# A change to a kernel

A Trainium2 kernel in raw Bass. Each change is traced through the code before it is run; then its result is given, and at the end why.

## The inputs

From the reference program:

~~~python
D_MODEL = 1024
BATCH = 1
SEQ = 1024
DEPTH = 1
N_META = 16
HEAD_DIM = 64
ATTN_HEADS = 8
ATTN_WIDTH = ATTN_HEADS * HEAD_DIM
CONV_WIDTH = D_MODEL - ATTN_WIDTH
CONV_GROUPS = CONV_WIDTH // HEAD_DIM
CONV_K = 3
BLOCK_Q = 128
N_EXPERT_GROUPS = 4
EXPERTS_PER_GROUP = 8
N_EXPERTS = N_EXPERT_GROUPS * EXPERTS_PER_GROUP
TOP_K = 2
D_EXPERT = 512
EXPERT_BLOCK = 128
EPS = 1e-6
MASK_VALUE = -1e30
SPLIT_SIZES = (ATTN_WIDTH, ATTN_WIDTH, ATTN_WIDTH, ATTN_HEADS, CONV_WIDTH, CONV_WIDTH, CONV_WIDTH)
PROJ_COLS = sum(SPLIT_SIZES)
SPLIT_POINTS = tuple(int(p) for p in np.cumsum(SPLIT_SIZES)[:-1])
kernel_name = "hymba_fox_shortconv_hiermoe_block"
_drawn_inputs = setup_inputs
def setup_inputs(seed: int = 0) -> dict:
    key = jax.random.key(seed)
    ks = jax.random.split(key, 20)
    def nrm(k, shape, scale):
        return jax.random.normal(k, shape, jnp.float32) * scale
    return {
        "x": nrm(ks[0], (BATCH, SEQ, D_MODEL), 1.0),
        "meta_tokens": nrm(ks[1], (N_META, D_MODEL), 1.0),
        "norm_mix_g": 1.0 + nrm(ks[2], (DEPTH, D_MODEL), 0.02),
        "w_in": nrm(ks[3], (DEPTH, D_MODEL, PROJ_COLS), D_MODEL ** -0.5),
        "b_forget": jax.random.uniform(ks[4], (DEPTH, ATTN_HEADS), jnp.float32, 1.0, 5.0),
        "q_norm_g": 1.0 + nrm(ks[5], (DEPTH, HEAD_DIM), 0.02),
        "k_norm_g": 1.0 + nrm(ks[6], (DEPTH, HEAD_DIM), 0.02),
        "conv_w": nrm(ks[7], (DEPTH, CONV_K, CONV_WIDTH), CONV_K ** -0.5),
        "attn_out_g": 1.0 + nrm(ks[8], (DEPTH, ATTN_WIDTH), 0.02),
        "conv_out_g": 1.0 + nrm(ks[9], (DEPTH, CONV_WIDTH), 0.02),
        "w_out": nrm(ks[10], (DEPTH, D_MODEL, D_MODEL), D_MODEL ** -0.5),
        "norm_ffn_g": 1.0 + nrm(ks[11], (DEPTH, D_MODEL), 0.02),
        "w_router_group": nrm(ks[12], (DEPTH, D_MODEL, N_EXPERT_GROUPS), D_MODEL ** -0.5),
        "b_router_group": nrm(ks[13], (DEPTH, N_EXPERT_GROUPS), 0.01),
        "w_router_expert": nrm(ks[14], (DEPTH, D_MODEL, N_EXPERTS), D_MODEL ** -0.5),
        "b_router_expert": nrm(ks[15], (DEPTH, N_EXPERTS), 0.01),
        "w_gate": nrm(ks[16], (DEPTH, N_EXPERTS, D_MODEL, D_EXPERT), D_MODEL ** -0.5),
        "w_up": nrm(ks[17], (DEPTH, N_EXPERTS, D_MODEL, D_EXPERT), D_MODEL ** -0.5),
        "w_down": nrm(ks[18], (DEPTH, N_EXPERTS, D_EXPERT, D_MODEL), D_EXPERT ** -0.5),
    }
def setup_inputs(seed=0):
    import zlib
    import numpy as np
    out = dict(_drawn_inputs(seed))
    spreads = {}
    factors = {'q_norm_g': 3.452,
     'k_norm_g': 3.147,
     'attn_out_g': 3.227,
     'conv_out_g': 3.105,
     'norm_ffn_g': 2.898,
     'b_router_group': 6.689,
     'b_router_expert': 5.342}
    for name, (base, spread) in spreads.items():
        noise = np.random.default_rng([zlib.crc32(name.encode()), seed]).standard_normal(out[name].shape)
        drawn = base * np.exp(spread * noise) if base else spread * noise
        out[name] = __import__('jax').numpy.asarray(drawn.astype(out[name].dtype))
    for name, factor in factors.items():
        out[name] = (out[name] * factor).astype(out[name].dtype)
    return out
~~~

## The kernel

This version passes the check below. Parts that the changes do not touch are left out, as marked.

~~~python
import concourse.bass as bass
from concourse import mybir
from contextlib import ExitStack
F32 = mybir.dt.float32
# ... lines 5 to 10 stand in the diff
P = 128
D = 1024
KT = D // P
T = 1024
NT = T // P
META = 16
KEYS = T + META
KPAD = KEYS + META
H = 8
HD = 64
AW = H * HD
CW = D - AW
CT = CW // P
AUG = HD + 2
NG = 4
NE = 32
EG = NE // NG
F = 512
FT = F // P
EPS = 1e-6
NEG = -1e30
MAX_OVER = 2 * T // P - 1
COLS = NE + MAX_OVER + 3
# ... lines 34 to 38 left out
BASE = 16512
class Plan:
    def __init__(self, nc, at, end):
        self.nc, self.at, self.end = nc, at, end
    def __call__(self, name, shape, dt=F32):
        n = 1
        for s in shape[1:]:
            n *= s
        size = n * (2 if dt == BF16 else 4)
        t = self.nc.alloc_sbuf_tensor_at(name, list(shape), dt, offset=self.at)
        self.at += -(-size // 32) * 32
        assert self.at <= self.end, (name, self.at, self.end)
        return t
# ... lines 52 to 84 left out
def groups(i):
    blocks = list(range(i + 2))
# ... lines 87 to 96 left out
def build(nc, x, meta, g_mix, w_in, b_forget, gq, gk, conv_w, g_attn, g_conv, w_out, g_ffn,
          w_rg, b_rg, w_re, b_re, w_gate, w_up, w_down, out):
    ctx = ExitStack()
    with ctx:
        def sem(name):
            return ctx.enter_context(nc.semaphore(name))
        top = BASE + 212800
        small = Plan(nc, BASE, BASE + 20000)
        ident = small("ident", [P, P])
# ... lines 106 to 118 left out
        gconvT = small("gconvT", [P, CT])
        convwT = small("convwT", [P, 3, CT])
        bf_b = small("bf_b", [P, H])
        gqk_b = small("gqk_b", [P, 2, HD])
        br_c = small("br_c", [NG + NE, 1])
        stat = small("stat", [P, 2, H])
        ms = small("ms", [P, 4])
        negmax = small("negmax", [P, 2])
        rowsum = small("rowsum", [P, 2, H])
        lT = small("lT", [P, T])
        logits = small("logits", [P, NT, NG + NE])
        tokcode = small("tokcode", [P, NT])
        gates = small("gates", [P, 2, NT])
        eps_b = small("eps_b", [P, 1])
        one_b = small("one_b", [P, 1])
# ... lines 134 to 140 stand in the diff
        p = Plan(nc, A0, top)
        uT = p("uT", [P, KT, KEYS])
        ring_at = p.at
        win = p("win", [P, 3, KT, AW + H])
        conv = p("conv", [P, CT, T])
        v_at = p.at
        v = p("v", [P, NT + 1, AW])
        qT_at = p.at
        qT = p("qT", [P, H, T])
        kT = p("kT", [P, H, KPAD])
        kn_at = p.at
        c_ = Plan(nc, qT_at, kn_at)
        xin = c_("xin", [P, 2, D])
        hn = c_("hn", [P, 2, D])
        sqj = c_("sqj", [P, D])
# ... lines 156 to 193 left out
        oc = Plan(nc, ring_at, v_at)
        rowhot = oc("rowhot", [P, 2 * NT, P])
        colhot = oc("colhot", [P, 2 * NT, COLS])
        over = oc("over", [P, 2, NE])
        nover = oc("nover", [P, NE])
        cnt = oc("cnt", [P, NE])
        bcmp = oc("bcmp", [P, MAX_OVER + 3, NE])
        r8 = [oc(f"r8_{n}", [P, 2, NT]) for n in range(10)]
        r4 = [oc(f"r4_{n}", [P, NT, NG]) for n in range(2)]
        tabf = [oc(f"tabf_{n}", [P, COLS]) for n in range(3)]
        iotag = oc("iotag", [P, NG])
        w_ = Plan(nc, v_at, top)
# ... lines 206 to 224 stand in the diff
        ONE_BANK = NH - H - 1
        def pt_bank(n, no):
            return 6 if no % 2 == 0 or n >= ONE_BANK else 2
        big = ps[:, :, :].rearrange("p b n -> p (b n)")
        def buf(job, width, rows=P):
            at = 3 * 512 * side(job)
            return big[0:rows, at:at + width]
        dram_u2 = nc.dram_tensor("u2_rows", [T, D], F32).ap()
        dram_h1 = nc.dram_tensor("h1_rows", [T, D], F32).ap()
        ys = nc.dram_tensor("expert_rows", [2 * T, D], F32).ap()
# ... lines 235 to 270 left out
        rows_out = sem("u2_rows_out")
        h1_out = sem("h1_rows_out")
        gexp_ready = sem("gexp_ready")
        route_ready = sem("route_ready")
        gate_ask = sem("gate_ask")
        gate_exp = sem("gate_exp")
# ... lines 277 to 303 stand in the diff
            eng.wait_ge(used[side(job)], uses(job))
        toks = [NT] + list(range(NT))
        def rows(t):
# ... lines 307 to 312 stand in the diff
        def width(i):
            return KPAD if i == NT - 1 else META + P * (i + 1)
        def banks(i):
            return -(-width(i) // 512)
# ... lines 317 to 323 left out
        def _(sp):
            w_in_k = w_in.rearrange("(k p) c -> p k c", p=P)
            def load_x(n):
                t = toks[n]
                if n >= 2:
                    sp.wait_ge(hn_ready, n - 1)
                src = meta[:, :] if t == NT else x[P * t:P * (t + 1), :]
                sp.dma_start(xin[0:rows(t), n % 2, :], src).then_inc(x_in[n % 2], 16)
            def load_chunk(u):
                s = u % 3
                if u >= 3:
                    wait_made(sp, ("B", u - 3))
# ... lines 336 to 339 left out
                else:
                    col = (COL_V, AW, 0)[u - CT]
                    n = AW + H if col == COL_V else AW
                    sp.dma_start(win[:, s, :, 0:n], w_in_k[:, :, col:col + n]).then_inc(win_in[s], 16)
# ... lines 344 to 355 left out
            wait_made(sp, ("Q", NT - 1))
            sp.dma_start(wo[:, :, :], w_out.rearrange("(k p) c -> p k c", p=P)).then_inc(wo_in, 16)
            sp.dma_start(gffn_b[:, :], g_ffn.partition_broadcast(P)).then_inc(wo_in, 16)
            for i in range(NT):
                if i:
                    wait_used(sp, ("W", i - 1))
                sp.dma_start(xr[:, :], x[P * i:P * (i + 1), :]).then_inc(xr_in, 16)
            sp.wait_ge(pv_done, NH)
            def load_expert(e, s):
                sp.dma_start(wg[:, s, :, :], w_gate[e].rearrange("(k p) f -> p k f", p=P)).then_inc(wg_in[s], 16)
                sp.dma_start(wu[:, s, :, :], w_up[e].rearrange("(k p) f -> p k f", p=P)).then_inc(wu_in[s], 16)
                sp.dma_start(wd[:, s, :, :], w_down[e].rearrange("(k p) f -> p k f", p=P)).then_inc(wd_in[s], 16)
            load_expert(0, 0)
# ... lines 369 to 395 stand in the diff
            def then(ins):
                count[0] += 1
                ins.then_inc(pool_step, 1)
                pool.wait_ge(pool_step, count[0])
            for tile_, value in ((ident, 0.0), (identb, 0.0), (maskb, 0.0), (tri, 1.0), (tris, 1.0),
                                 (ones, 1.0), (sel, 0.0), (eps_b, EPS), (one_b, 1.0), (blockones, 0.0), (lf, 0.0), (fz, 0.0), (kn, 1.0), (qn, 1.0)):
                then(nc.gpsimd.memset(tile_[:], value))
            for tile_, op, fill in ((ident, ALU.not_equal, 1.0), (identb, ALU.not_equal, 1.0)):
# ... lines 404 to 434 left out
            pool.wait_ge(conv_done, CT)
            nc.gpsimd.memset(kT[:, :, KEYS:], 0.0).then_inc(consts, 1)
            for i in range(NT):
                wait_used(pool, ("W", i))
# ... lines 439 to 449 stand in the diff
                pool.wait_ge(idx_ready, s + 1)
                nc.gpsimd.indirect_dma_start(
                    out=xg[:, s, :], out_offset=None, in_=dram_u2[:, :],
# ... lines 453 to 484 stand in the diff
        def _(pe):
            mm = nc.tensor.matmul
            def start(job):
                if uses(job) > 1:
                    pe.wait_ge(used[side(job)], uses(job) - 1)
            def done(job, last):
                last.then_inc(made[side(job)], 1)
            def turn_x(t, n):
# ... lines 493 to 496 left out
                for k in range(KT):
                    last = nc.tensor.transpose(buf(job, KT * P)[:, P * k:P * k + r],
                                               hn[0:r, n % 2, P * k:P * (k + 1)], ident[0:r, 0:r])
# ... lines 500 to 503 left out
            def channels(kind, c):
# ... lines 505 to 507 left out
                n_chunk, size, at = (2, 512, META) if kind == "B" else (3, (T + 2) // 3, META - 2)
                for j in range(n_chunk):
                    for k in range(KT):
                        last = mm(ps[:, 3 * side(job) + j, 0:size], win[:, c % 3, k, P * sect:P * (sect + 1)],
                                  uT[:, k, at + size * j:at + size * (j + 1)], start=(k == 0), stop=(k == KT - 1))
                done(job, last)
            def conv_mean(c):
# ... lines 515 to 517 left out
                for j in range(2):
                    last = mm(ps[:, 3 * side(job) + j, :], blockones[:, :], ysq[:, 512 * j:512 * (j + 1)],
                              start=True, stop=True)
                done(job, last)
            def tokens(job, slot, n_chunk, size):
# ... lines 523 to 525 left out
                for j in range(n_chunk):
                    for k in range(KT):
                        last = mm(ps[0:rows(t), 3 * side(job) + j, 0:size], uT[:, k, a:b],
                                  win[:, slot, k, size * j:size * (j + 1)], start=(k == 0), stop=(k == KT - 1))
                done(job, last)
            def turn_heads(job, n):
# ... lines 532 to 534 left out
                src, at = (kn, toks.index(t)) if kind == "KT" else (qn, t)
                r = rows(t)
                for h in range(H):
                    last = nc.tensor.transpose(buf(job, H * P)[0:AUG, P * h:P * h + r], src[0:r, at % 2, h, :],
                                               ident[0:r, 0:r])
                done(job, last)
            def scores(n):
# ... lines 542 to 546 left out
                size = width(i) // banks(i)
# ... lines 548 to 550 left out
                at = META + P * i - size * b
                done(job, mm(ps[:, b0 + b, at:size], identb[:, :], maskb[:, 0:size - at], start=False, stop=True))
            def turn(n, g):
# ... lines 554 to 560 left out
                for m, j in enumerate(groups(heads[n][0])[g]):
                    at = max(0, META + P * (j - 1))
                    last = nc.tensor.transpose(ps[:, pt_bank(n, no), P * m:P * (m + 1)],
                                               probs[:, n % 2, at:at + P], ident[:, :])
                last.then_inc(pt_made, 1)
            def times_v(n, part, parts):
# ... lines 567 to 570 left out
                blocks = [(g, j) for g, js in enumerate(gs) for j in js]
                for g, j in blocks[len(blocks) * part // parts:len(blocks) * (part + 1) // parts]:
# ... lines 573 to 577 left out
                    last = mm(ps[a:a + HD, OB, P * (h // 2):P * (h // 2 + 1)], v[0:r, t, HD * h:HD * (h + 1)],
                              pT[0:r, n % 2, P * j:P * (j + 1)], start=(j == 0), stop=(j == i + 1))
                    if j == i + 1:
                        last.then_inc(pv_done, 1)
            def extra(kind, i):
# ... lines 583 to 585 left out
                if kind == "N":
                    pe.wait_ge(l2_ready, i + 1)
                    last = nc.tensor.transpose(ps[0:H, b0, 0:P], l2[:, :], ident[:, :])
                elif kind == "M":
# ... lines 590 to 592 left out
                    for c in range(CT):
                        last = mm(ps[:, b0, P * c:P * (c + 1)], sel[:, c, :], l2T[:, :], start=False,
                                  stop=(c == CT - 1))
                elif kind == "W":
# ... lines 597 to 600 left out
                    for j in range(2):
                        for k in range(KT):
                            lhs = aT[:, k, :] if k < CT else conv[:, k - CT, P * i:P * (i + 1)]
                            last = mm(ps[:, b0 + j, :], lhs, wo[:, k, 512 * j:512 * (j + 1)],
                                      start=(k == 0), stop=(k == KT - 1))
                elif kind == "U":
                    pe.wait_ge(u2_ready, i + 1)
                    for k in range(KT):
                        last = nc.tensor.transpose(buf(job, D)[:, P * k:P * (k + 1)], u2[:, P * k:P * (k + 1)],
                                                   ident[:, :])
                else:
                    wait_used(pe, ("U", i))
                    for k in range(KT):
                        last = mm(ps[0:NG + NE, b0, 0:P], wr[:, k, :], u2T[:, k, :], start=(k == 0),
# ... lines 615 to 652 left out
            wait_used(pe, ("KT", NT - 1))
# ... lines 654 to 677 left out
            for t in range(NT):
                last = nc.tensor.transpose(ps[:, 3 * side(job), (NG + NE) * t:(NG + NE) * (t + 1)],
                                           lT[0:NG + NE, P * t:P * (t + 1)], ident[0:NG + NE, 0:NG + NE])
            done(job, last)
# ... lines 682 to 685 left out
            mm(ps[:, b0, 0:NT * NE], tris[:, :], both[:, :, :].rearrange("p t e -> p (t e)"), start=True, stop=False)
            mm(ps[:, b0, 0:NT * NE], ones[:, :], prev[:, 0:NT, :].rearrange("p t e -> p (t e)"),
               start=False, stop=True)
            done(job, mm(ps[:, b0, NT * NE:(NT + 1) * NE], ones[:, :], prev[:, NT, :], start=True, stop=True))
            job = ("TABLE", 0)
            start(job)
            pe.wait_ge(gate_ask, 3)
            for m in range(2 * NT):
                last = mm(ps[:, 3 * side(job), 0:COLS], rowhot[:, m, :], colhot[:, m, :],
# ... lines 695 to 731 stand in the diff
            A = nc.scalar.activation
            def then(ins):
                count[0] += 1
                ins.then_inc(act_step, 1)
                act.wait_ge(act_step, count[0])
            def inv_root(dst, src, scale):
                then(A(dst, src, ACT.Ln, bias=eps_b[0:dst.shape[0], :], scale=scale))
                return A(dst, dst, ACT.Exp, scale=-0.5)
            nc.scalar.preload_act_table_set("natural_log_exp_and_others")
            act.wait_ge(consts, 1)
            for n, t in enumerate(toks):
# ... lines 743 to 747 left out
                inv_root(ms[0:r, n % 2:n % 2 + 1], ms[0:r, n % 2:n % 2 + 1], 1.0 / D).then_inc(rs_ready, 1)
            def conv_root(c):
# ... lines 750 to 753 left out
                A(rsb[:, :], buf(("R", c), T), ACT.Ln, bias=eps_b[:, :]).then_inc(used[side(("R", c))], 1)
                wait_used(act, ("R", c))
                count[0] -= 1
                A(rsb[:, :], rsb[:, :], ACT.Exp, scale=-0.5).then_inc(rsb_ready, 1)
            for c in range(CT):
# ... lines 759 to 763 left out
                A(csb[:, :].rearrange("p (j n) -> p j n", j=3), ps[:, b0:b0 + 3, 0:(T + 2) // 3],
                  ACT.Copy).then_inc(used[side(job)], 1)
# ... lines 766 to 769 left out
                A(ysq[:, :], conv[:, c, :], ACT.Square).then_inc(ysq_ready, 1)
            for n, t in enumerate(toks):
# ... lines 772 to 776 left out
                A(fz[0:r, t, :], ps[0:r, b0 + 1, AW - VC:VC], ACT.Copy).then_inc(used[side(job)], 1)
# ... lines 778 to 781 left out
            A(fe[:, :, :], fe[:, :, :], ACT.Ln, bias=one_b[:, :]).then_inc(fe_ready, 1)
            n = 0
            for job in JOBS:
                kind, t = job[0], job[1]
                if kind in ("K", "Q"):
# ... lines 787 to 790 left out
                    A(sq[0:r, :], ps[0:r, 3 * side(job), :], ACT.Square).then_inc(sq_ready, 1)
# ... lines 792 to 794 left out
                elif kind in ("KT", "QT"):
# ... lines 796 to 799 left out
                    dst = kT[0:AUG, :, slice(*u_cols(t))] if kind == "KT" else qT[0:AUG, :, P * t:P * (t + 1)]
                    A(dst, buf(job, H * P)[0:AUG, :].rearrange("p (h n) -> p h n", h=H)[:, :, 0:r],
                      ACT.Copy).then_inc(used[side(job)], 1)
            def evict(n):
                for g, js in enumerate(groups(heads[n][0])):
                    no = group_no(n, g)
                    if no % 2:
# ... lines 807 to 809 left out
                        A(pT[:, n % 2, P * js[0]:P * (js[-1] + 1)], ps[:, pt_bank(n, no), 0:P * len(js)],
                          ACT.Copy).then_inc(pt_out[1], 1)
            def extra(kind, i):
                if kind == "ASQ":
# ... lines 814 to 816 left out
                    A(asq[:, :], ot[:, :], ACT.Square).then_inc(asq_ready, 1)
                elif kind == "ARS":
# ... lines 819 to 822 left out
                    A(rsa[:, :], ps[:, 3 * side(job), :], ACT.Ln).then_inc(used[side(job)], 1)
                    wait_used(act, job)
                    A(rsa[:, :], rsa[:, :], ACT.Exp, scale=-0.5).then_inc(rsa_ready, 1)
                elif kind == "URS":
                    wait_used(act, ("W", i))
                    then(A(u2sq[:, :], h1b[:, :], ACT.Square, accum_out=ms[:, 2:3]))
                    inv_root(ms[:, 2:3], ms[:, 2:3], 1.0 / D).then_inc(u2rs_ready, 1)
                else:
# ... lines 831 to 834 left out
                    A(u2T[:, :, :].rearrange("p k n -> p (k n)"), buf(job, D), ACT.Copy).then_inc(used[side(job)], 1)
            extras = {1: "ASQ", 3: "ARS", 5: "URS", 6: "U"}
            for n, (i, h) in enumerate(heads):
# ... lines 838 to 840 left out
                if n >= 2:
                    last = len(groups(heads[n - 2][0])) - 1
                    act.wait_ge(pt_made, group_no(n - 2, last) + 1)
                job = ("S", i, h)
                A(probs[:, n % 2, 0:width(i)].rearrange("p (b n) -> p b n", b=banks(i)),
# ... lines 846 to 849 left out
            evict(NH - 1)
            for kind in ("ASQ", "ARS", "URS", "U"):
                extra(kind, NT - 1)
            act.wait_ge(gate_ask, 1)
# ... lines 854 to 877 stand in the diff
            V = nc.vector
            def then(ins):
                count[0] += 1
                ins.then_inc(dve_step, 1)
                dve.wait_ge(dve_step, count[0])
# ... lines 883 to 887 left out
            def take_turned(t):
# ... lines 889 to 891 left out
                V.tensor_tensor(uT[:, :, a:b], buf(job, KT * P).rearrange("p (k n) -> p k n", k=KT)[:, :, 0:r],
                                bc(gmixT[:, :], [P, KT, r]), ALU.mult).then_inc(used[side(job)], 1)
            for n, t in enumerate(toks):
# ... lines 895 to 898 left out
                V.tensor_scalar(hn[0:r, n % 2, :], xin[0:r, n % 2, :], ms[0:r, n % 2:n % 2 + 1], None,
                                ALU.mult).then_inc(hn_ready, 1)
# ... lines 901 to 905 left out
            def conv_norm(c):
                dve.wait_ge(rsb_ready, c + 1)
                V.scalar_tensor_tensor(conv[:, c, :], conv[:, c, :], gconvT[:, c:c + 1], rsb[:, :],
                                       ALU.mult, ALU.mult).then_inc(conv_done, 1)
            for c in range(CT):
# ... lines 911 to 914 left out
                V.tensor_tensor(uc[:, :].rearrange("p (j n) -> p j n", j=3), ps[:, b0:b0 + 3, 0:(T + 2) // 3],
                                csb[:, :].rearrange("p (j n) -> p j n", j=3), ALU.mult).then_inc(used[side(job)], 1)
# ... lines 917 to 923 left out
                V.tensor_tensor(y, y, buf(job, T), ALU.mult).then_inc(used[side(job)], 1)
# ... lines 925 to 931 left out
            V.scalar_tensor_tensor(fe[:, :, :], fz[:, :, :], -1.0, fz[:, :, :], ALU.mult, ALU.max).then_inc(f_ready, 1)
# ... lines 933 to 951 left out
            for kind, t in [j for j in JOBS if j[0] in ("K", "Q")]:
# ... lines 953 to 956 left out
                V.tensor_reduce(stat[0:r, n % 2, :], sq[0:r, :].rearrange("p (h d) -> p h d", h=H), AX.X,
                                ALU.add).then_inc(ss_ready, 1)
                at = toks.index(t) if kind == "K" else t
                dst = (kn if kind == "K" else qn)[0:r, at % 2, :, :]
                if at >= 2:
                    wait_made(dve, ("KT", toks[at - 2]) if kind == "K" else ("QT", at - 2))
# ... lines 963 to 967 left out
                src = ps[0:r, 3 * side(job), :].rearrange("p (h d) -> p h d", h=H)
                V.tensor_tensor(dst[:, :, 0:HD], src, bc(stat[0:r, n % 2, :], [r, H, HD]),
                                ALU.mult).then_inc(used[side(job)], 1)
                wait_used(dve, job)
                if kind == "Q":
                    V.tensor_tensor(dst[:, :, 0:HD], dst[:, :, 0:HD],
                                    gqk_b[:, 0, :].unsqueeze(1).broadcast_to([P, H, HD]),
                                    ALU.mult).then_inc(kn_ready, 1)
                else:
                    dve.sem_inc(kn_ready, 1)
                n += 1
            def extra(kind, i):
                if kind == "O":
# ... lines 981 to 984 left out
                    V.tensor_tensor(l2[:, :], rowsum[:, i % 2, :], rowsum[:, i % 2, :],
                                    ALU.mult).then_inc(l2_ready, 1)
# ... lines 987 to 990 left out
                elif kind == "M":
# ... lines 992 to 994 left out
                    V.tensor_tensor(aT[:, :, :].rearrange("p k n -> p (k n)"), ot[:, :], rsa[:, :],
                                    ALU.mult).then_inc(aT_ready, 1)
                elif kind == "W":
# ... lines 998 to 1002 left out
                    V.tensor_tensor(h1b[:, :], buf(job, D), xr[:, :], ALU.add).then_inc(used[side(job)], 1)
                elif kind == "U2":
                    dve.wait_ge(u2rs_ready, i + 1)
                    if i:
                        dve.wait_ge(rows_out, 16 * i)
                        wait_made(dve, ("U", i - 1))
                    V.scalar_tensor_tensor(u2[:, :], h1b[:, :], ms[:, 2:3], gffn_b[:, :], ALU.mult,
                                           ALU.mult).then_inc(u2_ready, 1)
                else:
                    job = ("L", i)
                    wait_made(dve, job)
                    V.tensor_scalar(lT[0:NG + NE, P * i:P * (i + 1)], ps[0:NG + NE, 3 * side(job), 0:P],
                                    br_c[:, :], None, ALU.add).then_inc(used[side(job)], 1)
# ... lines 1016 to 1075 left out
            V.tensor_tensor(r4[0][:, :, :], gl, bc(gmax, [P, NT, NG]), ALU.subtract).then_inc(gate_ask, 1)
# ... lines 1077 to 1100 left out
            then(V.tensor_scalar(lim, iota128[:, 1:8], float(P), None, ALU.mult))
            c7 = cmp7[:, :, 0:7]
            then(V.tensor_tensor(c7, bc(cnt[:, :], [P, NE, 7]), lim.unsqueeze(1).broadcast_to([P, NE, 7]), ALU.is_gt))
            then(V.tensor_reduce(nover[:, :], c7, AX.X, ALU.add))
            then(V.tensor_copy(over[:, 0, :], nover[:, :]))
            cur = 0
            for d in (1, 2, 4, 8, 16):
                then(V.tensor_copy(over[:, 1 - cur, 0:d], over[:, cur, 0:d]))
                then(V.tensor_tensor(over[:, 1 - cur, d:], over[:, cur, d:], over[:, cur, 0:NE - d], ALU.add))
                cur = 1 - cur
            end = over[:, cur, :]
            begin = over[:, 1 - cur, :]
            NX = COLS - NE
            then(V.tensor_tensor(bcmp[:, 0:NX, :], end.unsqueeze(1).broadcast_to([P, NX, NE]),
                                 bc(iota128[:, 0:NX], [P, NX, NE]), ALU.is_le))
# ... lines 1116 to 1122 stand in the diff
                then(V.tensor_reduce(ovs[:, k, :], et[:, :, :], AX.X, ALU.add))
            lim1 = lim.unsqueeze(1).broadcast_to([P, 16, 7])
            c16 = t256[:, :, 8:15]
            flat = r8[4][:, :, :].rearrange("p k t -> p (k t)")
            then(V.tensor_tensor(c16, bc(flat, [P, 16, 7]), lim1, ALU.is_ge))
            then(V.tensor_reduce(r8[5][:, :, :].rearrange("p k t -> p (k t)"), c16, AX.X, ALU.add))
            then(V.scalar_tensor_tensor(row, jblk, -float(P), rank, ALU.mult, ALU.add))
            then(V.tensor_scalar(gt0, jblk, 0.0, None, ALU.is_gt))
            then(V.scalar_tensor_tensor(col, jblk, float(NE - 1), ovs, ALU.add, ALU.add))
            then(V.tensor_tensor(col, col, r8[3][:, :, :], ALU.subtract))
            then(V.tensor_tensor(col, col, gt0, ALU.mult))
            then(V.tensor_tensor(col, col, r8[3][:, :, :], ALU.add))
            code = r8[0][:, :, :]
            V.tensor_copy(code[:, 0, :], tokcode[:, :])
            then(V.tensor_scalar(code[:, 1, :], tokcode[:, :], float(T), None, ALU.add))
            for k in range(2):
                for t in range(NT):
                    m = NT * k + t
                    V.tensor_scalar(rowhot[:, m, :], iota128[:, :], row[:, k, t:t + 1], None, ALU.is_equal)
                    ins = V.tensor_scalar(colhot[:, m, :], iota128[:, 0:COLS], col[:, k, t:t + 1],
                                          code[:, k, t:t + 1], ALU.is_equal, ALU.mult)
# ... lines 1144 to 1147 left out
            V.tensor_copy(c, buf(job, COLS)).then_inc(used[side(job)], 1)
            wait_used(dve, job)
            then(V.tensor_scalar(pad, c, 0.5, float(NOWHERE), ALU.is_lt, ALU.mult))
            then(V.scalar_tensor_tensor(pad, c, -1.0, pad, ALU.add, ALU.add))
            V.tensor_copy(stab[:, :], pad)
# ... lines 1153 to 1176 stand in the diff
          "b_router_expert", "w_gate", "w_up", "w_down"]
def kernel(**inputs):
    import numpy as _np
    import concourse.bacc as _bacc
    from concourse import mybir as _mybir
# ... lines 1182 to 1194 left out
~~~

## The check

Each version is built for the chip and then run in the instruction-level simulator with its race detector on. The run must end, and the outputs must be finite and agree with the reference within bounds. A version can fail by a data race, a semaphore race, a deadlock, NaN or inf, wrong values, a read of memory that it has not written, or a refusal by the build. The simulator fills memory that was never written with NaN and refuses most reads of bytes that still belong to an earlier tile.

## Change 1, to the kernel above

~~~diff
--- before.py
+++ after.py
@@ -5,6 +5,7 @@
 BF16 = mybir.dt.bfloat16
 I32 = mybir.dt.int32
 U32 = mybir.dt.uint32
+F32R = mybir.dt.float32r
 ALU = mybir.AluOpType
 ACT = mybir.ActivationFunctionType
 AX = mybir.AxisListType
@@ -134,7 +135,7 @@
         gtab = small("gtab", [P, COLS], I32)
         stab = small("stab", [P, COLS], I32)
         bexp = small("bexp", [P, COLS], I32)
-        nblocks = small("nblocks", [P, 1], I32)
+        last_pair = small("last_pair", [P, 1], I32)
         idxg = small("idxg", [P, 2], I32)
         idxs = small("idxs", [P, 2], I32)
         A0 = small.at
@@ -206,19 +207,23 @@
         wg = w_("wg", [P, 2, KT, F])
         wu = w_("wu", [P, 2, KT, F])
         wd = w_("wd", [P, 2, FT, D])
-        e_ = Plan(nc, oc.at, v_at)
+        raw = {"g": wg, "u": wu, "d": wd}
+        f_ = Plan(nc, A0, v_at - 4 * (2 * 2 * D))
+        sil = f_("sil", [P, F])
+        hid = f_("hid", [P, F])
+        xh = f_("xh", [P, KT, P], F32R)
+        xl = f_("xl", [P, KT, P], F32R)
+        hh = f_("hh", [P, FT, P], F32R)
+        hl = f_("hl", [P, FT, P], F32R)
+        wh = f_("wh", [P, 2, KT, F], F32R)
+        wl = f_("wl", [P, 2, KT, F], F32R)
+        e_ = Plan(nc, v_at - 4 * (2 * 2 * D), v_at)
         xg = e_("xg", [P, 2, D])
         yb = e_("yb", [P, 2, D])
-        f_ = Plan(nc, A0, ring_at)
-        xT = f_("xT", [P, KT, P])
-        sil = f_("sil", [P, F])
-        hid = f_("hid", [P, F])
-        hidT = f_("hidT", [P, FT, P])
-        g_ = Plan(nc, f_.at, ring_at)
-        h1t = g_("h1t", [P, 2, D])
         l_ = Plan(nc, v_at, top)
-        y0 = l_("y0", [P, 2, D])
-        y1 = l_("y1", [P, 2, D])
+        h1t = l_("h1t", [P, NT, D])
+        y0 = l_("y0", [P, NT, D])
+        y1 = l_("y1", [P, NT, D])
         ps = ctx.enter_context(nc.psum_tensor("ps", [P, 8, 512], F32))
         OB = 7
         NH = H * NT
@@ -277,27 +282,27 @@
         wg_in = [sem("wg_in_0"), sem("wg_in_1")]
         wu_in = [sem("wu_in_0"), sem("wu_in_1")]
         wd_in = [sem("wd_in_0"), sem("wd_in_1")]
-        g_done = sem("g_done")
-        u_done = sem("u_done")
-        y_done = [sem("y_done_0"), sem("y_done_1")]
         xg_in = [sem("xg_in_0"), sem("xg_in_1")]
         x_turned = sem("x_turned")
-        xT_dve = sem("xT_dve")
-        xT_act = sem("xT_act")
+        xh_ready = sem("xh_ready")
+        xl_ready = sem("xl_ready")
+        w_high = {m: sem(f"high_parts_{m}") for m in "gud"}
+        w_low = {m: sem(f"low_parts_{m}") for m in "gud"}
+        w_used = sem("halves_used")
         sil_ready = sem("sil_ready")
         hid_ready = sem("hid_ready")
         hid_turned = sem("hid_turned")
-        hidT_ready = sem("hidT_ready")
-        yb_dve = sem("yb_dve")
-        yb_act = sem("yb_act")
+        hh_ready = sem("hh_ready")
+        hl_ready = sem("hl_ready")
+        y_taken = sem("y_taken")
         ys_out = [sem("ys_out_0"), sem("ys_out_1")]
         idx_ready = sem("idx_ready")
         pool_pass = sem("pool_pass")
         yb_free = sem("yb_free")
         all_out = sem("all_expert_rows_out")
-        y_in = [sem("y_in_0"), sem("y_in_1")]
+        y_in = [sem(f"y_in_{t}") for t in range(NT)]
         fin_ready = sem("fin_ready")
-        fin_out = [sem("fin_out_0"), sem("fin_out_1")]
+        fin_out = sem("fin_out")
         def wait_made(eng, job):
             eng.wait_ge(made[side(job)], uses(job))
         def wait_used(eng, job):
@@ -307,6 +312,17 @@
             return META if t == NT else P
         def u_cols(t):
             return (0, META) if t == NT else (META + P * t, META + P * (t + 1))
+        w_in_sems = {"g": wg_in, "u": wu_in, "d": wd_in}
+        def used_after(m, b):
+            if m == "last d":
+                return 6 * b + 6
+            if isinstance(b, int) and b == 0 and m != "d":
+                return {"g": 2, "u": 4}[m]
+            return 6 * b + {"g": 0, "u": 2, "d": 10}[m]
+        def half(t, s, n):
+            size = KT * F // 2
+            k = t[:, s, :, :].rearrange("p k f -> p (k f)")
+            return k[:, size * n:size * (n + 1)]
         heads = [(i, h) for i in range(NT) for h in range(H)]
         qk = [("K", t) for t in toks] + [("Q", t) for t in range(NT)]
         NPAR = 12
@@ -369,27 +385,19 @@
             wait_used(sp, ("W", NT - 1))
             load_expert(1, 1)
             sp.wait_ge(route_ready, 1)
-            nb = sp.value_load(nblocks[0:1, 0:1], min_val=NE, max_val=NE + MAX_OVER)
-            with sp.Fori(2, nb, 2) as i:
+            last = sp.value_load(last_pair[0:1, 0:1], min_val=NE - 2, max_val=NE + MAX_OVER - 1)
+            with sp.Fori(2, last + 2, 2) as i:
                 for s in range(2):
                     e = sp.value_load(bexp[0:1, bass.ds(i + s, 1)], min_val=0, max_val=NE - 1)
-                    sp.wait_ge(g_done, i + s - 1)
-                    sp.dma_start(wg[:, s, :, :], w_gate[bass.ds(e, 1)].rearrange("o (k p) f -> p (o k) f", p=P)
-                                 ).then_inc(wg_in[s], 16)
-                    sp.wait_ge(u_done, i + s - 1)
-                    sp.dma_start(wu[:, s, :, :], w_up[bass.ds(e, 1)].rearrange("o (k p) f -> p (o k) f", p=P)
-                                 ).then_inc(wu_in[s], 16)
-                    sp.wait_ge(y_done[s], i // 2)
-                    sp.dma_start(wd[:, s, :, :], w_down[bass.ds(e, 1)].rearrange("o (k p) f -> p (o k) f", p=P)
-                                 ).then_inc(wd_in[s], 16)
+                    for m, src in (("g", w_gate), ("u", w_up), ("d", w_down)):
+                        sp.wait_ge(w_low[m], 2 * (i + s) - 2)
+                        sp.dma_start(raw[m][:, s, :, :], src[bass.ds(e, 1)].rearrange("o (k p) f -> p (o k) f", p=P)
+                                     ).then_inc(w_in_sems[m][s], 16)
             sp.wait_ge(all_out, 1)
             for t in range(NT):
-                s = t % 2
-                if t >= 2:
-                    sp.wait_ge(fin_out[s], 16 * (t // 2))
                 for dst, src in ((h1t, dram_h1[P * t:P * (t + 1), :]), (y0, ys[P * t:P * (t + 1), :]),
                                  (y1, ys[T + P * t:T + P * (t + 1), :])):
-                    sp.dma_start(dst[:, s, :], src).then_inc(y_in[s], 16)
+                    sp.dma_start(dst[:, t, :], src).then_inc(y_in[t], 16)
         @block.gpsimd
         def _(pool):
             count = [0]
@@ -439,11 +447,11 @@
                 pool.dma_start(dram_h1[P * i:P * (i + 1), :], h1b[:, :]).then_inc(h1_out, 16)
                 pool.wait_ge(u2_ready, i + 1)
                 pool.dma_start(dram_u2[P * i:P * (i + 1), :], u2[:, :]).then_inc(rows_out, 16)
-            pool.wait_ge(rows_out, 16 * NT)
-            pool.wait_ge(route_ready, 1)
             nc.gpsimd.memset(xg[:], 0.0).then_inc(pool_step, 1)
             count[0] += 1
             pool.wait_ge(pool_step, count[0])
+            pool.wait_ge(rows_out, 16 * NT)
+            pool.wait_ge(route_ready, 1)
             last_token, last_row = pool.to_reg(T - 1), pool.to_reg(2 * T - 1)
             for s in range(2):
                 nc.gpsimd.tensor_copy(idxg[:, s:s + 1], gtab[:, s:s + 1]).then_inc(idx_ready, 1)
@@ -453,32 +461,33 @@
                     in_offset=bass.IndirectOffsetOnAxis(ap=idxg[:, s:s + 1].bitcast(U32), axis=0),
                     bounds_check=last_token, oob_is_err=False).then_inc(xg_in[s], 16)
                 pool.sem_inc(yb_free, 1)
-            nb = pool.value_load(nblocks[0:1, 0:1], min_val=NE, max_val=NE + MAX_OVER)
-            with pool.Fori(0, nb, 2) as i:
+            last = pool.value_load(last_pair[0:1, 0:1], min_val=NE - 2, max_val=NE + MAX_OVER - 1)
+            def gather(b, s):
+                pool.wait_ge(x_turned, b - 1)
+                nc.gpsimd.tensor_copy(idxg[:, s:s + 1], gtab[:, bass.ds(b, 1)]).then_inc(idx_ready, 1)
+                pool.wait_ge(idx_ready, 2 * b - 1)
+                pool.sem_inc(pool_pass, 1)
+                nc.gpsimd.indirect_dma_start(
+                    out=xg[:, s, :], out_offset=None, in_=dram_u2[:, :],
+                    in_offset=bass.IndirectOffsetOnAxis(ap=idxg[:, s:s + 1].bitcast(U32), axis=0),
+                    bounds_check=last_token, oob_is_err=False).then_inc(xg_in[s], 16)
+            def scatter(b, s, n_idx):
+                nc.gpsimd.tensor_copy(idxs[:, s:s + 1], stab[:, bass.ds(b, 1)]).then_inc(idx_ready, 1)
+                pool.wait_ge(idx_ready, n_idx)
+                pool.wait_ge(y_taken, b + 2)
+                pool.sem_inc(pool_pass, 1)
+                nc.gpsimd.indirect_dma_start(
+                    out=ys[:, :], in_=yb[:, s, :], in_offset=None,
+                    out_offset=bass.IndirectOffsetOnAxis(ap=idxs[:, s:s + 1].bitcast(U32), axis=0),
+                    bounds_check=last_row, oob_is_err=False).then_inc(ys_out[s], 16)
+                pool.wait_ge(ys_out[s], 16 * ((b - s) // 2 + 1))
+                pool.sem_inc(yb_free, 1)
+            with pool.Fori(0, last, 2) as i:
                 for s in range(2):
-                    nc.gpsimd.tensor_copy(idxs[:, s:s + 1], stab[:, bass.ds(i + s, 1)]).then_inc(idx_ready, 1)
-                    pool.wait_ge(idx_ready, 2 * (i + s) + 3)
-                    pool.wait_ge(yb_dve, i + s + 2)
-                    pool.wait_ge(yb_act, i + s + 2)
-                    pool.sem_inc(pool_pass, 1)
-                    nc.gpsimd.indirect_dma_start(
-                        out=ys[:, :], in_=yb[:, s, :], in_offset=None,
-                        out_offset=bass.IndirectOffsetOnAxis(ap=idxs[:, s:s + 1].bitcast(U32), axis=0),
-                        bounds_check=last_row, oob_is_err=False).then_inc(ys_out[s], 16)
-                    pool.wait_ge(x_turned, i + s + 1)
-                    nc.gpsimd.tensor_copy(idxg[:, s:s + 1], gtab[:, bass.ds(i + s + 2, 1)]).then_inc(idx_ready, 1)
-                    pool.wait_ge(idx_ready, 2 * (i + s) + 4)
-                    pool.sem_inc(pool_pass, 1)
-                    nc.gpsimd.indirect_dma_start(
-                        out=xg[:, s, :], out_offset=None, in_=dram_u2[:, :],
-                        in_offset=bass.IndirectOffsetOnAxis(ap=idxg[:, s:s + 1].bitcast(U32), axis=0),
-                        bounds_check=last_token, oob_is_err=False).then_inc(xg_in[s], 16)
-                    pool.wait_ge(ys_out[s], 16 * (i // 2 + 1))
-                    pool.sem_inc(yb_free, 1)
-            pairs = (nb + 1) // 2
+                    gather(i + s + 2, s)
+                    scatter(i + s, s, 2 * (i + s) + 4)
             for s in range(2):
-                pool.wait_ge(ys_out[s], 16 * pairs)
-                pool.wait_ge(xg_in[s], 16 * pairs + 16)
+                scatter(last + s, s, 2 * last + 3 + s)
             pool.wait_ge(h1_out, 16 * NT)
             pool.sem_inc(all_out, 1)
         @block.tensor
@@ -695,37 +704,58 @@
                           start=(m == 0), stop=(m == 2 * NT - 1))
             done(job, last)
             pe.wait_ge(route_ready, 1)
-            nb = pe.value_load(nblocks[0:1, 0:1], min_val=NE, max_val=NE + MAX_OVER)
-            with pe.Fori(0, nb, 2) as i:
+            final = pe.value_load(last_pair[0:1, 0:1], min_val=NE - 2, max_val=NE + MAX_OVER - 1)
+            def turn_tokens(b, s):
+                pe.wait_ge(xg_in[s], 16 * ((b - s) // 2 + 1))
+                for k in range(KT):
+                    last = nc.tensor.transpose(big[:, P * k:P * (k + 1)], xg[:, s, P * k:P * (k + 1)], ident[:, :])
+                last.then_inc(x_turned, 1)
+            def product(m, b, slot, first):
+                if first:
+                    pe.wait_ge(xl_ready, b + 1)
+                for n in range(2):
+                    pe.wait_ge(w_low[m], 2 * b + n + 1)
+                    for k in range(KT // 2 * n, KT // 2 * (n + 1)):
+                        o = ps[:, 2 if m == "g" else 3, :]
+                        mm(o, xh[:, k, :], wh[:, slot, k, :], start=(k == 0), stop=False)
+                        mm(o, xh[:, k, :], wl[:, slot, k, :], start=False, stop=False)
+                        last = mm(o, xl[:, k, :], wh[:, slot, k, :], start=False, stop=(k == KT - 1))
+                    last.then_inc(w_used, 1)
+            def turn_hidden(b):
+                pe.wait_ge(hid_ready, b + 1)
+                for k in range(FT):
+                    last = nc.tensor.transpose(ps[:, 4, P * k:P * (k + 1)], hid[:, P * k:P * (k + 1)], ident[:, :])
+                last.then_inc(hid_turned, 1)
+            def down(b, slot):
+                pe.wait_ge(hl_ready, b + 1)
+                pe.wait_ge(y_taken, b + 1)
+                for n in range(2):
+                    pe.wait_ge(w_low["d"], 2 * b + n + 1)
+                    for k in range(FT // 2 * n, FT // 2 * (n + 1)):
+                        for j in range(2):
+                            o, r = ps[:, 5 + j, :], 2 * k + j
+                            mm(o, hh[:, k, :], wh[:, slot, r, :], start=(k == 0), stop=False)
+                            mm(o, hh[:, k, :], wl[:, slot, r, :], start=False, stop=False)
+                            last = mm(o, hl[:, k, :], wh[:, slot, r, :], start=False, stop=(k == FT - 1))
+                    last.then_inc(w_used, 1)
+            def blocks(b, s, more):
+                pe.wait_ge(sil_ready, b + 1)
+                product("g", b + 1, s, True)
+                turn_hidden(b)
+                product("u", b + 1, 1 - s, False)
+                if more:
+                    turn_tokens(b + 2, s)
+                down(b, s)
+            turn_tokens(0, 0)
+            product("g", 0, 0, True)
+            product("u", 0, 1, False)
+            turn_tokens(1, 1)
+            with pe.Fori(0, final, 2) as i:
                 for s in range(2):
-                    pair = i // 2 + 1
-                    pe.wait_ge(xg_in[s], 16 * pair)
-                    for k in range(KT):
-                        last = nc.tensor.transpose(big[:, P * k:P * (k + 1)], xg[:, s, P * k:P * (k + 1)], ident[:, :])
-                    last.then_inc(x_turned, 1)
-                    pe.wait_ge(wg_in[s], 16 * pair)
-                    pe.wait_ge(xT_dve, i + s + 1)
-                    pe.wait_ge(xT_act, i + s + 1)
-                    for k in range(KT):
-                        last = mm(ps[:, 2, :], xT[:, k, :], wg[:, s, k, :], start=(k == 0), stop=(k == KT - 1))
-                    last.then_inc(g_done, 1)
-                    pe.wait_ge(wu_in[s], 16 * pair)
-                    for k in range(KT):
-                        last = mm(ps[:, 3, :], xT[:, k, :], wu[:, s, k, :], start=(k == 0), stop=(k == KT - 1))
-                    last.then_inc(u_done, 1)
-                    pe.wait_ge(hid_ready, i + s + 1)
-                    for k in range(FT):
-                        last = nc.tensor.transpose(ps[:, 4, P * k:P * (k + 1)], hid[:, P * k:P * (k + 1)], ident[:, :])
-                    last.then_inc(hid_turned, 1)
-                    pe.wait_ge(wd_in[s], 16 * pair)
-                    pe.wait_ge(hidT_ready, i + s + 1)
-                    pe.wait_ge(yb_dve, i + s + 1)
-                    pe.wait_ge(yb_act, i + s + 1)
-                    for j in range(2):
-                        for k in range(FT):
-                            last = mm(ps[:, 5 + j, :], hidT[:, k, :], wd[:, s, k, 512 * j:512 * (j + 1)],
-                                      start=(k == 0), stop=(k == FT - 1))
-                    last.then_inc(y_done[s], 1)
+                    blocks(i + s, s, True)
+            blocks(final, 0, False)
+            turn_hidden(final + 1)
+            down(final + 1, 1)
         @block.scalar
         def _(act):
             count = [0]
@@ -854,24 +884,53 @@
             A(r4[0][:, :, :], r4[0][:, :, :], ACT.Exp)
             A(r8[0][:, 0, :], r8[0][:, 0, :], ACT.Exp).then_inc(gate_exp, 1)
             act.wait_ge(route_ready, 1)
-            nc.scalar.sem_inc(yb_act, 1)
-            nb = act.value_load(nblocks[0:1, 0:1], min_val=NE, max_val=NE + MAX_OVER)
-            with act.Fori(0, nb, 2) as i:
+            nc.scalar.sem_inc(y_taken, 1)
+            last = act.value_load(last_pair[0:1, 0:1], min_val=NE - 2, max_val=NE + MAX_OVER - 1)
+            def high_x(b):
+                act.wait_ge(x_turned, b + 1)
+                A(xh[:, :, :].rearrange("p k n -> p (k n)"), big[:, 0:D], ACT.Copy).then_inc(xh_ready, 1)
+            def high(m, b, s, slot, after):
+                act.wait_ge(w_in_sems[m][s], 16 * ((b - s) // 2 + 1))
+                for n in range(2):
+                    if after is not None:
+                        act.wait_ge(w_used, after - 5 + n)
+                    A(half(wh, slot, n), half(raw[m], s, n), ACT.Copy).then_inc(w_high[m], 1)
+            def silu(b):
+                act.wait_ge(w_used, used_after("g", b))
+                A(sil[:, :], ps[:, 2, :], ACT.Silu).then_inc(sil_ready, 1)
+            def high_hidden(b):
+                act.wait_ge(hid_turned, b + 1)
+                A(hh[:, :, :].rearrange("p k n -> p (k n)"), ps[:, 4, :], ACT.Copy).then_inc(hh_ready, 1)
+            def take_y(b, s, after):
+                act.wait_ge(w_used, after)
+                act.wait_ge(yb_free, b + 1)
+                A(yb[:, s, :], big[:, 5 * 512:7 * 512], ACT.Copy).then_inc(y_taken, 1)
+            def blocks(b, s, more):
+                high("u", b + 1, 1 - s, 1 - s, used_after("u", b + 1))
+                high_hidden(b)
+                silu(b + 1)
+                high("d", b, s, s, used_after("d", b))
+                if more:
+                    high_x(b + 2)
+                    high("g", b + 2, s, 1 - s, used_after("g", b + 2))
+                take_y(b, s, used_after("d", b))
+            high_x(0)
+            high("g", 0, 0, 0, None)
+            high("u", 0, 0, 1, None)
+            silu(0)
+            high("g", 1, 1, 0, used_after("g", 1))
+            high_x(1)
+            with act.Fori(0, last, 2) as i:
                 for s in range(2):
-                    act.wait_ge(x_turned, i + s + 1)
-                    A(xT[:, KT // 2:, :].rearrange("p k n -> p (k n)"), ps[:, 1, :], ACT.Copy).then_inc(xT_act, 1)
-                    act.wait_ge(g_done, i + s + 1)
-                    A(sil[:, :], ps[:, 2, :], ACT.Silu).then_inc(sil_ready, 1)
-                    act.wait_ge(hid_turned, i + s + 1)
-                    A(hidT[:, :, :].rearrange("p k n -> p (k n)"), ps[:, 4, :], ACT.Copy).then_inc(hidT_ready, 1)
-                    act.wait_ge(y_done[s], i // 2 + 1)
-                    act.wait_ge(yb_free, i + s + 1)
-                    A(yb[:, s, 512:], ps[:, 6, :], ACT.Copy).then_inc(yb_act, 1)
+                    blocks(i + s, s, True)
+            blocks(last, 0, False)
+            high_hidden(last + 1)
+            high("d", last + 1, 1, 1, used_after("last d", last + 1))
+            take_y(last + 1, 1, used_after("last d", last + 1))
             for t in range(NT):
                 act.wait_ge(fin_ready, t + 1)
-                act.dma_start(out[P * t:P * (t + 1), :], h1t[:, t % 2, :]).then_inc(fin_out[t % 2], 16)
-            for s in range(2):
-                act.wait_ge(fin_out[s], 16 * (NT // 2))
+                act.dma_start(out[P * t:P * (t + 1), :], h1t[:, t, :]).then_inc(fin_out, 16)
+            act.wait_ge(fin_out, 16 * NT)
         @block.vector
         def _(dve):
             count = [0]
@@ -1116,7 +1175,8 @@
             then(V.tensor_reduce(tabf[0][:, 0:NX], bcmp[:, 0:NX, :], AX.X, ALU.add))
             V.tensor_scalar(bexp[:, NE:], tabf[0][:, 0:NX], float(NE - 1), None, ALU.min)
             V.tensor_copy(bexp[:, 0:NE], iota128[:, 0:NE])
-            V.tensor_scalar(nblocks[:, :], end[:, NE - 1:NE], float(NE), None, ALU.add)
+            then(V.tensor_scalar(last_pair[:, :], end[:, NE - 1:NE], float(NE - 1), None, ALU.add))
+            V.tensor_scalar(last_pair[:, :], last_pair[:, :], -2, None, ALU.bitwise_and)
             then(V.tensor_tensor(begin, end, nover[:, :], ALU.subtract))
             for k, one in ((0, one0), (1, one1)):
                 then(V.tensor_tensor(et[:, :, :], one[:, :, :], begin.unsqueeze(1).broadcast_to([P, NT, NE]), ALU.mult))
@@ -1153,24 +1213,50 @@
             then(V.tensor_scalar(hi, c, T + 0.5, -float(T), ALU.is_gt, ALU.mult))
             V.tensor_tensor(gtab[:, :], pad, hi, ALU.add).then_inc(route_ready, 1)
             dve.wait_ge(route_ready, 1)
-            dve.sem_inc(yb_dve, 1)
-            nb = dve.value_load(nblocks[0:1, 0:1], min_val=NE, max_val=NE + MAX_OVER)
-            with dve.Fori(0, nb, 2) as i:
+            last = dve.value_load(last_pair[0:1, 0:1], min_val=NE - 2, max_val=NE + MAX_OVER - 1)
+            def rest(dst, src, high_part):
+                return V.tensor_tensor(dst, src, high_part.bitcast(F32), ALU.subtract)
+            def low_x(b):
+                dve.wait_ge(xh_ready, b + 1)
+                rest(xl[:, :, :].rearrange("p k n -> p (k n)"), big[:, 0:D],
+                     xh[:, :, :].rearrange("p k n -> p (k n)")).then_inc(xl_ready, 1)
+            def low(m, b, s, slot):
+                for n in range(2):
+                    dve.wait_ge(w_high[m], 2 * b + n + 1)
+                    rest(half(wl, slot, n), half(raw[m], s, n), half(wh, slot, n)).then_inc(w_low[m], 1)
+            def hidden(b):
+                dve.wait_ge(sil_ready, b + 1)
+                dve.wait_ge(w_used, used_after("u", b))
+                V.tensor_tensor(hid[:, :], sil[:, :], ps[:, 3, :], ALU.mult).then_inc(hid_ready, 1)
+            def low_hidden(b):
+                dve.wait_ge(hh_ready, b + 1)
+                rest(hl[:, :, :].rearrange("p k n -> p (k n)"), ps[:, 4, :],
+                     hh[:, :, :].rearrange("p k n -> p (k n)")).then_inc(hl_ready, 1)
+            def blocks(b, s, more):
+                low("u", b + 1, 1 - s, 1 - s)
+                low_hidden(b)
+                low("d", b, s, s)
+                hidden(b + 1)
+                if more:
+                    low_x(b + 2)
+                    low("g", b + 2, s, 1 - s)
+            low_x(0)
+            low("g", 0, 0, 0)
+            low("u", 0, 0, 1)
+            hidden(0)
+            low("g", 1, 1, 0)
+            low_x(1)
+            with dve.Fori(0, last, 2) as i:
                 for s in range(2):
-                    dve.wait_ge(x_turned, i + s + 1)
-                    V.tensor_copy(xT[:, 0:KT // 2, :].rearrange("p k n -> p (k n)"), ps[:, 0, :]).then_inc(xT_dve, 1)
-                    dve.wait_ge(sil_ready, i + s + 1)
-                    dve.wait_ge(u_done, i + s + 1)
-                    V.tensor_tensor(hid[:, :], sil[:, :], ps[:, 3, :], ALU.mult).then_inc(hid_ready, 1)
-                    dve.wait_ge(y_done[s], i // 2 + 1)
-                    dve.wait_ge(yb_free, i + s + 1)
-                    V.tensor_copy(yb[:, s, 0:512], ps[:, 5, :]).then_inc(yb_dve, 1)
+                    blocks(i + s, s, True)
+            blocks(last, 0, False)
+            low_hidden(last + 1)
+            low("d", last + 1, 1, 1)
             for t in range(NT):
-                s = t % 2
-                dve.wait_ge(y_in[s], 48 * (t // 2 + 1))
-                then(V.scalar_tensor_tensor(h1t[:, s, :], y0[:, s, :], gates[:, 0, t:t + 1], h1t[:, s, :],
+                dve.wait_ge(y_in[t], 48)
+                then(V.scalar_tensor_tensor(h1t[:, t, :], y0[:, t, :], gates[:, 0, t:t + 1], h1t[:, t, :],
                                             ALU.mult, ALU.add))
-                V.scalar_tensor_tensor(h1t[:, s, :], y1[:, s, :], gates[:, 1, t:t + 1], h1t[:, s, :],
+                V.scalar_tensor_tensor(h1t[:, t, :], y1[:, t, :], gates[:, 1, t:t + 1], h1t[:, t, :],
                                        ALU.mult, ALU.add).then_inc(fin_ready, 1)
 _ORDER = ["x", "meta_tokens", "norm_mix_g", "w_in", "b_forget", "q_norm_g", "k_norm_g", "conv_w", "attn_out_g",
           "conv_out_g", "w_out", "norm_ffn_g", "w_router_group", "b_router_group", "w_router_expert",
~~~

### Trace

1. Hunks in order.
   - `F32R` is added.
   - `nblocks` becomes `last_pair` (I32).
   - `f_`, `e_`, `l_` are re-planned: `xh/xl/hh/hl/wh/wl` in F32R, `xg/yb` just below `v_at`, `h1t/y0/y1` with NT slots.
   - Semaphores: `w_high`, `w_low`, `w_used`, `xh_ready`, `xl_ready`, `hh_ready`, `hl_ready`, `y_taken`, eight `y_in`, one `fin_out`.
   - Helpers `used_after` and `half`.
   - SP reloads raw weights behind `w_low`; final loads lose their slots.
   - Pool: the memset of `xg` moves ahead of two waits; gather and scatter are split.
   - PE: three-product matmuls, banks 0-6, pipelined by one block.
   - ACT writes the high parts, DVE the low parts; `last_pair` is computed with `bitwise_and`.

2. Space. `uT` is 33280 bytes, `win` 49920, `conv` 16384, so `v_at` = A0+99584 and `f_` ends at A0+83200. `sil`, `hid`, `hh`, `hl` take 2048 each (8192), `xh`, `xl` 4096 each (8192), `wh`, `wl` 32768 each (65536): 81920 in all, which fits. `Plan` counts F32R as 4 bytes. `e_` needs 16384 and has exactly that. `l_` needs 98304, the size of `wg`+`wu`+`wd` from the same `v_at`.

3. `xg` and `yb` now lie exactly on `conv`. Can the earlier memset destroy `conv` while PE reads it for "W"? The loop before it ends with `pool.wait_ge(u2_ready, i + 1)` at i=7; `u2` 7 is built from `h1b`, which is the evicted "W" 7 product. All `conv` reads are finished. `oc` sums to under 16 KiB from `ring_at`, while `xg` starts 49920 bytes above it.

4. `wh` spans A0+16384 to A0+49152, over `oc`. Its first write is in `high("g", 0, 0, 0, None)`, after ACT waits `route_ready`, incremented by the closing `gtab` instruction. `rowhot` and `colhot` were read by the TABLE matmuls before that. Closed for the tables.

5. `wl` and `wh` cover nearly all the old `win` area. Could they meet `u2` or `h1b` DMA reads? For `u2`, ACT reaches `wh` after `x_turned`, hence after `xg_in`, hence after `pool.wait_ge(rows_out, 16 * NT)`. For `h1b`, the only printed wait for the full `h1_out` is the late one on Pool. Where `h1b` lies, and whether lines 1016 to 1075 wait on it, is left out. This remains open, with no printed conflict.

6. `last_pair`: for `end`=3, 34 & -2 = 34; for 0, 31 & -2 = 30; for 15, 46. These match min `NE - 2` and max 46. The second instruction reads the first after `then`. The operand is I32, and the Trainium skill's scalar-operand page says bit-vector mode takes an immediate as a raw 32-bit pattern, so -2 masks bit 0. The largest table column used is 47, of 50.

7. `w_used` on PE. Prologue: g0 gives 1,2; u0 gives 3,4. Block 0: g1 5,6; u1 7,8; d0 9,10. Block 1: g2 11,12; u2 13,14; d1 15,16. `used_after` gives g1=6, u1=8, d0=10, g2=12, d1=16. Final d(f+1) follows d(f) at 6f+10 and ends at 6f+12, equal to `6 * b + 6` for b=f+1. All agree.

8. Slots of `wh`/`wl`: g0 0, u0 1, g1 0, u1 1, d0 0, g2 1, u2 0, d1 1, g3 0: strictly alternating. `act.wait_ge(w_used, after - 5 + n)` must name the same half of the job two earlier. g1 waits 1,2 (g0); u1 3,4 (u0); d0 5,6 (g1); g2 7,8 (u1). Final d waits 6f+7, 6f+8, which is u(f+1), also slot 1. DVE writes `wl` only after `w_high`, so it inherits the order.

9. Does the split by `half` match PE's k ranges? Each half is 2048 elements: rows 0-3 and 4-7 of 512. g and u use k 0-3, 4-7. Down uses `r = 2 * k + j`: k 0,1 give rows 0-3. It matches, and row r is the right half of `wd` row k.

10. Raw reload: block b waits `w_low[m]` at 2b-2, which is both halves of block b-2. Block 2 waits 2, block 3 waits 4. DVE low comes after ACT high, so both readers are done. ACT waits `16 * ((b - s) // 2 + 1)`: block 2, slot 0, 32.

11. Is `xh` overwritten under u(b+1)? `high_x(b+2)` waits `x_turned` b+3, and `turn_tokens(b+2)` follows u(b+1) on PE. The skill's tensor page says matmuls complete in program order, so those reads are done. Banks 0,1 are rewritten after PE passed `xl_ready` b+2, and `xl` follows `xh`.

12. Other banks. Bank 2: g(b+1) waits `sil_ready` b+1. Bank 3: u(b+1) follows `hid_ready` b+1. Bank 4: down(b-1) waited `hl_ready` b. Banks 5,6: down waits `y_taken` b+1, initial 1 included. ACT then DVE on banks 0,1 and 4 are chained by `xh_ready` and `hh_ready`, so no two engines share a bank. Each DVE operation has at most one PSUM input, as the PSUM page requires.

13. `hh` reuse: ACT's `take_y(b-1)` waited for d(b-1). `sil` reuse: `high_hidden(b)` waited `hid_turned`, hence `hid_ready`. `hid` reuse: `hidden(b+1)` waits u(b+1), which PE issues after `turn_hidden(b)`.

14. Pool counts: gather(2) makes `idx_ready` 3, waits 3; scatter(0) makes 4, waits 4; gather(3) 5; scatter(1) 6. After the loop 2·last+2, then 2·last+3 and 2·last+4. `yb_free` reaches b+3 after scatter b, so `take_y(2)` at 3 needs scatter(0). Closed.

15. Cycle? PE block 0 wants gather 2, issued before scatter 0. Block 1 wants gather 3, after scatter 0, which needs `take_y(0)`, already at the end of ACT block 0. DVE's `hidden(b+1)` needs silu(b+1) and u(b+1), and u needs low u(b+1), which DVE does first. ACT's `high_x(b+2)` needs gather b+2 and u(b+1). d(b) needs high and low d(b), issued before `take_y(b)`. In the tail, `take_y(last+1)` wants last+2, which scatter(last-1) gives. No cycle.

16. Accumulation: only the first k=0 product has `start`; banks 5 and 6 hold separate groups. F32R operands are written by ACT and DVE in that dtype, both sides alike, and `rest` subtracts the rounded value via `bitcast(F32)`. The three products omit only low×low, so values stay near fp32.

17. Final loads overwrite raw weights after `all_out`; that follows the last scatter, the last `y_taken`, all `w_used` and so all `w_low`. Each `y_in[t]` reaches 48 from three loads. `fin_out` 128 is eight stores.

18. Nothing printed fails. The riskiest new access is ACT overwriting a `wh` half under PE, closed by `act.wait_ge(w_used, after - 5 + n)`. What remains is the unseen placement of `h1b` and the builder's handling of F32R and the integer mask. The forecast is a pass.

Verdict before the run: it passes the check (chance of passing: 70 in 100).

### Result

The version passed the check.

## Why change 1 passed

A near version failed with a semaphore race:

~~~text
SemaphoreRace: DVE (I-5817) waits for semaphore $178 y_in >= 48, which can be met by SP (I-306) (incremented it to 16), SP (I-307) (incremented it to 32), SP (I-308) (incremented it to 48) and also by SP (I-320) (incremented it to 240), SP (I-321) (incremented it to 256), SP (I-322) (incremented it to 272): on hardware the wait may pass after either.
~~~

From that version to this one:

~~~diff
--- before.py
+++ after.py
@@ -301,5 +301,5 @@
         yb_free = sem("yb_free")
         all_out = sem("all_expert_rows_out")
-        y_in = sem("y_in")
+        y_in = [sem(f"y_in_{t}") for t in range(NT)]
         fin_ready = sem("fin_ready")
         fin_out = sem("fin_out")
@@ -398,5 +398,5 @@
                 for dst, src in ((h1t, dram_h1[P * t:P * (t + 1), :]), (y0, ys[P * t:P * (t + 1), :]),
                                  (y1, ys[T + P * t:T + P * (t + 1), :])):
-                    sp.dma_start(dst[:, t, :], src).then_inc(y_in, 16)
+                    sp.dma_start(dst[:, t, :], src).then_inc(y_in[t], 16)
         @block.gpsimd
         def _(pool):
@@ -1254,5 +1254,5 @@
             low("d", last + 1, 1, 1)
             for t in range(NT):
-                dve.wait_ge(y_in, 48 * (t + 1))
+                dve.wait_ge(y_in[t], 48)
                 then(V.scalar_tensor_tensor(h1t[:, t, :], y0[:, t, :], gates[:, 0, t:t + 1], h1t[:, t, :],
                                             ALU.mult, ALU.add))
~~~

The near version broke in the final combine. The change gives `h1t`, `y0` and `y1` NT slots and drops the SP's slot wait on `fin_out[s]`, so SP issues all 24 loads with no wait between tiles. The near version counted them on one `y_in`, and DVE waited `48 * (t + 1)`.

Its message says `y_in >= 48` can be met by I-306 to I-308 and also by I-320 to I-322. Those are increments 15 to 17 of the 24: the last load of tile 4 and the first two of tile 5. SP issues them after tile 0's loads, but no wait orders their increments of `y_in` after those of tile 0's loads.

The rule comes from the message and the DMA skill page: a DMA's SDMA engines finish independently, and two DMAs in flight that share a semaphore can fill each other's count. The page reports stale data for that on trn2.

Here `y_in[t]` receives exactly three increments, and `dve.wait_ge(y_in[t], 48)` needs all of them, so the wait names its tile. The old kernel was protected by its two semaphores plus the slot wait on `fin_out[s]`. `fin_out` is now one semaphore, but its only wait is for the whole total, `16 * NT`, so all eight stores must land.

The trace in hindsight. The forecast was right. Step 17 counted the deciding place, "Each `y_in[t]` reaches 48 from three loads", but did not say why one shared semaphore would fail; the last step named the `wh` overwrite as the riskiest access instead. The recounted figures agree: the byte sums of step 2, the `w_used` series of step 7, the slot alternation of step 8 and the `idx_ready` counts of step 14. The pass settles, for the simulator, the doubt of step 5 about `h1b` and step 6's integer mask. Step 16's "values stay near fp32" rested on a guess about float32r; the check's bounds held. Step 5 rested on left-out lines.

To carry over. When a change removes slot waits so that loads of several tiles are in flight at once, check that each wait's semaphore is incremented only by the loads which that wait counts, or by loads ordered after the wait or after the increments it counts.
